# A change to a kernel

A Trainium2 kernel in Tile. Each change is traced through the code before it is run; then its result is given, and at the end why.

## The inputs

From the reference program:

~~~python
D_MODEL = 1024
BATCH = 1
SEQ = 512
DEPTH = 1
N_MEM = 256
A_HEADS = 8
A_HEAD_DIM = 64
A_WIDTH = A_HEADS * A_HEAD_DIM
IDX_HEADS = 8
IDX_DIM = 64
TOPK_MAX = 256
Q_BLOCK = 128
CONV_WIDTH = 512
CONV_K = 3
X_HEADS = 4
X_HEAD_DIM = D_MODEL // X_HEADS
D_FF = 2816
ROPE_THETA = 10000.0
EPS = 1e-6
SPLITS = (A_WIDTH, A_HEAD_DIM, A_HEAD_DIM, IDX_HEADS * IDX_DIM, IDX_DIM, IDX_HEADS,
          CONV_WIDTH, CONV_WIDTH, CONV_WIDTH, D_MODEL, D_MODEL)
IN_WIDTH = (A_WIDTH + 2 * A_HEAD_DIM + IDX_HEADS * IDX_DIM + IDX_DIM + IDX_HEADS
            + 3 * CONV_WIDTH + 2 * D_MODEL)
kernel_name = "hybrid_dsa_shortconv_gated_block"
_drawn_inputs = setup_inputs
def setup_inputs(seed: int = 0) -> dict:
    key = jax.random.key(seed)
    ks = iter(jax.random.split(key, 32))
    def w(shape, fan_in):
        return jax.random.normal(next(ks), (DEPTH,) + shape, jnp.float32) * fan_in ** -0.5
    def gain(n):
        return 1.0 + 0.05 * jax.random.normal(next(ks), (DEPTH, n), jnp.float32)
    x = jax.random.normal(next(ks), (BATCH, SEQ, D_MODEL), jnp.float32)
    mem = jax.random.normal(next(ks), (BATCH, N_MEM, D_MODEL), jnp.float32)
    return {
        "x": x,
        "mem": mem,
        "ffn1_pre_g": gain(D_MODEL),
        "ffn1_post_g": gain(D_MODEL),
        "ffn1_w1": w((D_MODEL, D_FF), D_MODEL),
        "ffn1_w3": w((D_MODEL, D_FF), D_MODEL),
        "ffn1_w2": w((D_FF, D_MODEL), D_FF),
        "mix_pre_g": gain(D_MODEL),
        "mix_post_g": gain(D_MODEL),
        "w_in": w((D_MODEL, IN_WIDTH), D_MODEL),
        "conv_w": w((CONV_K, CONV_WIDTH), CONV_K),
        "w_a_out": w((A_WIDTH, D_MODEL), A_WIDTH),
        "w_b_out": w((CONV_WIDTH, D_MODEL), CONV_WIDTH),
        "w_out": w((D_MODEL, D_MODEL), D_MODEL),
        "mem_g": gain(D_MODEL),
        "xattn_pre_g": gain(D_MODEL),
        "xattn_post_g": gain(D_MODEL),
        "xattn_w_q": w((D_MODEL, D_MODEL), D_MODEL),
        "xattn_w_kv": w((D_MODEL, 2 * D_MODEL), D_MODEL),
        "xattn_w_o": w((D_MODEL, D_MODEL), D_MODEL),
        "ffn2_pre_g": gain(D_MODEL),
        "ffn2_post_g": gain(D_MODEL),
        "ffn2_w1": w((D_MODEL, D_FF), D_MODEL),
        "ffn2_w3": w((D_MODEL, D_FF), D_MODEL),
        "ffn2_w2": w((D_FF, D_MODEL), D_FF),
    }
def setup_inputs(seed=0):
    import zlib
    import numpy as np
    out = dict(_drawn_inputs(seed))
    spreads = {}
    factors = {'ffn2_pre_g': 3.087, 'ffn2_post_g': 4.123}
    for name, (base, spread) in spreads.items():
        noise = np.random.default_rng([zlib.crc32(name.encode()), seed]).standard_normal(out[name].shape)
        drawn = base * np.exp(spread * noise) if base else spread * noise
        out[name] = __import__('jax').numpy.asarray(drawn.astype(out[name].dtype))
    for name, factor in factors.items():
        out[name] = (out[name] * factor).astype(out[name].dtype)
    return out
~~~

## The kernel

This version passes the check below. Parts that the changes do not touch are left out, as marked.

~~~python
from contextlib import ExitStack
import numpy as np
import concourse.bass as bass
import concourse.tile as tile
from concourse import mybir
from concourse.masks import make_identity
F32 = mybir.dt.float32
F32R = mybir.dt.float32r
AF = mybir.ActivationFunctionType
ALU = mybir.AluOpType
AX = mybir.AxisListType
PSUM = bass.MemoryType.PSUM
P = 128
D = 1024
T = 512
NM = 256
KD = D // P
SLABS = (6, 4, 6, 6)
NF = 22
# ... lines 20 to 22 left out
EPS = 1e-6
NEG = -3.0e38
TAKEN = -3.4e38
CUT = -3.2e38
OFF = -1.0e30
# ... lines 28 to 42 stand in the diff
        up = []
        for j in range(j0, j0 + n, 2):
            if j < PLAIN:
                up += [("plain", j), ("plain", j + 1)]
            else:
                up += [("quad", j, 0), ("quad", j, 1)]
# ... lines 49 to 55 stand in the diff
    return ap.bitcast(F32)
class Weights:
    def __init__(self, tc, raw_pool, pool, items):
        self.nc, self.raw_pool, self.pool = tc.nc, raw_pool, pool
        self.items, self.groups, self.jobs, self.where = items, [], [], []
        room = 0
        for n, item in enumerate(items):
            src = item[0]
# ... lines 64 to 94 left out
        self.raw, self.ready, self.held = {}, {}, {}
# ... lines 96 to 109 left out
        _, c, end = self.jobs[j]
        return (2 if isinstance(c, str) else 1) if end is None else -(-(end - c) // PIECE)
    def split(self, src):
        shape = list(src.shape)
        w = int(np.prod(shape[1:]))
        if w <= PIECE:
            t = self.pool.tile([P, 2, w], F32R, tag="s", name="whl", bufs=SLOTS)
            hi, lo = t[:, 0], t[:, 1]
        else:
            hi, lo = (self.pool.tile(shape, F32R, tag="s", name=n, bufs=SLOTS) for n in ("wh", "wl"))
        self.nc.scalar.copy(hi, src)
        self.nc.vector.tensor_sub(lo, src, f32(hi))
        if len(shape) == 3:
            return [(hi[:, i], lo[:, i]) for i in range(shape[1])]
        return [(hi, lo)]
    def prepare(self, j):
        g, c, end = self.jobs[j]
# ... lines 127 to 150 left out
    def unit(self, cols=P):
        j, o = self.where[self.ni]
        left, res = self.items[self.ni][0].shape[1], []
        self.ni += 1
        while left:
            (hi, lo), = self.fetch(j)
            e = min(o + left, hi.shape[1])
            res += [(hi[:, c:c + cols], lo[:, c:c + cols]) for c in range(o, e, cols)]
            left -= e - o
            j, o = j + 1, 0
        return res
# ... lines 162 to 167 left out
    def __init__(self, tc, engine):
        self.tc, self.engine, self.on = tc, engine, False
    def __getattr__(self, name):
        f = getattr(self.engine, name)
        def g(*args, **kwargs):
            ins = f(*args, **kwargs)
            if self.on:
                self.tc.keep_in_program_order(ins)
            return ins
        return g
def build(tc, a, out):
    nc = tc.nc
    vec = InOrder(tc, nc.vector)
    ctx = ExitStack()
    with ctx:
        con = ctx.enter_context(tc.tile_pool(name="con", bufs=1))
        wp = ctx.enter_context(tc.tile_pool(name="wp", bufs=RAW))
        big = ctx.enter_context(tc.tile_pool(name="big", bufs=SLOTS))
        evp = ctx.enter_context(tc.tile_pool(name="evp", bufs=EV))
        sm = ctx.enter_context(tc.tile_pool(name="sm", bufs=1))
        acc = ctx.enter_context(tc.tile_pool(name="acc", bufs=ACC, space=PSUM))
        aux = ctx.enter_context(tc.tile_pool(name="aux", bufs=8 - ACC, space=PSUM))
        def slot(shape, dt, name):
            return big.tile(shape, dt, tag="s", name=name, bufs=SLOTS)
# ... lines 192 to 194 left out
        def rows_of(name, n=KD):
            ts = [slot([P, 2, T], F32, name) for _ in range(n // 2)]
            return [ts[i // 2][:, i % 2] for i in range(n)]
        def ev(shape, dt, name):
            return evp.tile(shape, dt, tag="ev", name=name, bufs=EV)
        def bank(name):
            return acc.tile([P, 512], F32, tag="acc", name=name, bufs=ACC)
        def xbank(name, other=False):
            if other:
                return bank(name)
            return aux.tile([P, 512], F32, tag="aux", name=name, bufs=8 - ACC)
        def early(offset):
            return tc.high_priority(offset=offset)
        ones = con.tile([P, 1], F32, name="ones")
        vec.memset(ones, 1.0)
        warm = con.tile([P, 1], F32, name="warm")
        nc.scalar.activation(warm, ones, AF.Sqrt)
# ... lines 212 to 219 stand in the diff
            if ffn == 2:
                w_in = a["w_in"]
                order += [w_in[0], a["w_vi"]] + [w_in[i] for i in range(1, 9 + 12)]
                order += [a["w_b"][f] for f in range(KD)] + [w_in[21 + f] for f in range(KD)]
                order += [w_in[29 + f] for f in range(GATES)]
                for f in range(KD):
                    order += [w_in[29 + f]] * (f >= GATES) + [a["w_a"][f]]
# ... lines 227 to 246 stand in the diff
            load_x(q, HALVES[0])
        ws.load(3)
        for q in range(4):
            load_x(q, HALVES[1])
        def gain(name, i):
            g = GAINS.index(name)
            return gains[:, g, i:i + 1]
        def split(dst_h, dst_l, src):
            nc.scalar.copy(dst_h, src)
            vec.tensor_sub(dst_l, src, f32(dst_h))
        def split_scaled(dst_h, dst_l, src, s):
            nc.scalar.activation(dst_h, src, AF.Copy, scale=s)
            vec.scalar_tensor_tensor(dst_l, src, s, f32(dst_h), op0=ALU.mult, op1=ALU.subtract)
        def mm3(ps, wh, wl, xh, xl, first, last):
            nc.tensor.matmul(ps, wh, xh, start=first, stop=False)
            nc.tensor.matmul(ps, wh, xl, start=False, stop=False)
            nc.tensor.matmul(ps, wl, xh, start=False, stop=last)
        def product(ps, w, x, sl=FULL, ks=None):
            for k in range(len(w)) if ks is None else ks:
                (wh, wl), t = w[k], x[k]
# ... lines 267 to 282 stand in the diff
                nc.tensor.matmul(ps[:, t:t + 1], total[:, t * P:(t + 1) * P], ones, start=True, stop=True)
            v = sm.tile([P, 4], F32, name="v", bufs=2)[:, :n]
            y = sm.tile([P, 4], F32, name="y", bufs=2)[:, :n]
# ... lines 286 to 294 left out
        def to_rows(r, y, n, scale=1.0):
            ps = xbank("ps_rows")
            for t in range(n):
                nc.tensor.matmul(ps[:, t * P:(t + 1) * P], y[:, t:t + 1].to_broadcast([P, P]), ident,
# ... lines 299 to 347 stand in the diff
            def make(i):
                def f(u, sl):
                    m = cols.get(i, P)
                    if i not in held:
                        held[i] = ws.unit(m)
# ... lines 353 to 396 stand in the diff
            factors = ws.quad()
# ... lines 398 to 405 stand in the diff
            def both(ap):
                return ap.to_broadcast([P, 2, T // 2])
# ... lines 408 to 421 left out
                vec.tensor_sub(o[:, 1], o[:, 1], p5)
            times("t4", p34[:, 1])
# ... lines 424 to 459 stand in the diff
                        pa, pb = bank("pa"), bank("pb")
                        product(pa, ws.unit(), u)
                        product(pb, ws.unit(), u)
# ... lines 463 to 477 stand in the diff
                    th, tl = (slot([P, 2, T], F32R, n) for n in ("hidh", "hidl"))
# ... lines 479 to 509 stand in the diff
        def rotate(pa, pb, n, c0, c1):
            w = c1 - c0
            co, si = cos[:n, c0:c1], sin[:n, c0:c1]
            ts, res = [], []
            for x, z, op, nm in ((pa, pb, ALU.subtract, "ra"), (pb, pa, ALU.add, "rb")):
                t1, t2 = ev([P, T], F32, nm), ev([P, T], F32, "rt")
# ... lines 516 to 524 left out
        def queries(dst, g, c0, ps=None):
# ... lines 526 to 535 left out
        ps = ph[0]
        ah, al, bh, bl = rotate(ps[0:64], ps[64:128], 64, 0, T)
        for r, (hi, lo) in enumerate(((ah, al), (bh, bl), (ah, al), (bh, bl))):
            for dst, c in ((k_idx, 0), (k_att, 32)):
                for x, y_ in ((0, hi), (1, lo)):
# ... lines 541 to 556 stand in the diff
        bt = slot([P, 1024], F32, "bias")
        bias = [bt[:, 0:256], bt[:, 256:512], sm.tile([P, 384], F32, name="bias2"), bt[:, 512:1024]]
# ... lines 559 to 588 left out
        with early(-BEHIND):
            select((1,))
            select((2, 3))
# ... lines 592 to 598 stand in the diff
                p = [t[:, c] for t in pp for c in range(n)]
                mx = sm.tile([P, 4], F32, name="mx", bufs=2)
                ssum = sm.tile([P, 4], F32, name="ssum", bufs=2)
# ... lines 602 to 610 left out
                for hp in range(4):
                    nc.scalar.activation(p[hp][:, :w], p[hp][:, :w], AF.Exp, bias=mx[:, hp:hp + 1], scale=0.125,
                                         accum_out=ssum[:, hp:hp + 1])
                vec.reciprocal(ssum, ssum)
# ... lines 615 to 634 stand in the diff
                yield from attend(j)
        bg = behind()
# ... lines 637 to 641 left out
        yb = []
        for c in range(4):
# ... lines 644 to 650 stand in the diff
            s = ev([P, T], F32, "cv")
            nc.scalar.activation(s, z, AF.Copy, scale=convw[:, c, 2:3])
            for k in (1, 0):
# ... lines 654 to 660 stand in the diff
            vec.tensor_mul(s, s, pb)
# ... lines 662 to 669 stand in the diff
            py = bank("pyb")
            product(py, ws.unit(), yb)
            nc.scalar.copy(mb[f], py)
            step(STEPS[1][f])
        for f in range(KD):
            pg = bank("pgb")
# ... lines 676 to 678 left out
        ga = rows_of("ga", GATES)
# ... lines 680 to 684 left out
        for _ in bg:
# ... lines 686 to 688 left out
        for f in range(KD):
            if f < GATES:
                g = ga[f]
            else:
                pg, g = bank("pga"), ev([P, T], F32, "g")
                product(pg, ws.unit(), u)
                gate(pg, g)
            py = bank("pya")
            product(py, ws.unit(), ot)
            vec.scalar_tensor_tensor(g, g, 1.0, py, op0=ALU.add, op1=ALU.mult)
# ... lines 699 to 708 stand in the diff
            nc.sync.dma_start(mts[q], a["mem"][:, 4 * q:4 * q + 4])
        mt, mrow = new_total()[:, :NM], new_rows()[:, :NM]
        for i in range(KD):
            squares_add(mt, mem[i], i == 0)
        to_rows(mrow, inverse_rms(mt, 2), 2)
        mns = [slot([P, 2, 2, NM], F32R, "mn") for _ in range(4)]
        mn = [(t[:, 0, i], t[:, 1, i]) for t in mns for i in range(2)]
        for i in range(KD):
# ... lines 717 to 740 stand in the diff
            for k2 in range(0, KD, 2):
                for k, (wh, wl) in enumerate(ws.unit(T), start=k2):
                    for mi in range(2):
# ... lines 744 to 746 left out
                        nc.tensor.matmul(pv[mi], ml[:, ms], wh, start=False, stop=k == KD - 1)
            for mi in range(2):
                vx[mi][c] = pair("vx")
# ... lines 750 to 759 stand in the diff
            mx = sm.tile([P, 4], F32, name="xm", bufs=3)
            for t2 in range(2):
                ps = xbank("pxl", t2 == 0)
                for t in range(2):
                    tt = 2 * t2 + t
                    o = ps[:, t * NM:(t + 1) * NM]
                    for d in range(2):
                        f = 2 * hd + d
                        tok = slice(tt * P, (tt + 1) * P)
# ... lines 769 to 804 left out
        for f in range(KD):
            ps = bank("pq")
            product(ps, ws.unit(), u)
            xquery(ps)
# ... lines 809 to 823 stand in the diff
        partly((2, 3), range(0, 4))
# ... lines 825 to 871 stand in the diff
def _layout(inp):
    a = {}
    a["x"] = inp["x"][0].T.reshape(KD, P, T).transpose(1, 0, 2)
    a["mem"] = inp["mem"][0].T.reshape(KD, P, NM).transpose(1, 0, 2)
    a["gains"] = np.stack([inp[g][0].reshape(KD, P).T for g in GAINS], axis=1)
# ... lines 877 to 883 stand in the diff
    def halves(q):
        q = q.reshape(D, 2, 4, 2, 32)
        return [np.ascontiguousarray(q[:, g, :, c]).reshape(D, P) for g in range(2) for c in range(2)]
    keys = np.concatenate([ki[:, :32], ka[:, :32], ki[:, 32:], ka[:, 32:]], axis=1)
    cols = [keys] + halves(qi) + halves(qa)
    for c in range(4):
        cols += [x[:, c * P:(c + 1) * P] for x in (gc, ci, gb)]
    cols += [gbr, ga]
    a["w_in"] = _blocks(np.concatenate(cols, axis=1))
# ... lines 893 to 904 stand in the diff
    ang = (np.arange(T, dtype=np.float32)[None, :] * inv[:, None].astype(np.float32)).astype(np.float64)
    return {"cos": np.tile(np.cos(ang).astype(np.float32), (4, 1)), "sin": np.tile(np.sin(ang).astype(np.float32), (4, 1))}
def kernel(**inputs):
# ... lines 908 to 911 left out
    nc = _bacc.Bacc("TRN2", target_bir_lowering=False, num_devices=1, dynamic_dma_scratch_size=4096)
    aps = {}
# ... lines 914 to 922 stand in the diff
~~~

## The check

Each version is built for the chip and then run in the instruction-level simulator with its race detector on. The run must end, and the outputs must be finite and agree with the reference within bounds. A version can fail by a data race, a semaphore race, a deadlock, NaN or inf, wrong values, a read of memory that it has not written, or a refusal by the build. The simulator fills memory that was never written with NaN and refuses most reads of bytes that still belong to an earlier tile. Tile gives a tile its slot at its first write; tiles of one tag take their slots in the order in which the code first writes them, while other ready work may be reordered; a deadlock over slots is found when the kernel is built.

## Change 1, to the kernel above

~~~diff
--- before.py
+++ after.py
@@ -28,15 +28,18 @@
 UNIT = 1024
 PIECE = 512
 FIRST = 4
-SLOTS, RAW, EV, ACC = 39, 6, 10, 6
+SLOTS, RAW, EV, ACC = 42, 6, 10, 6
 PIECES_AHEAD = 8
 BEHIND, AHEAD, EVAC = 700, 400, 40
 STEPS = ((2, 2, 2, 2), (1, 0, 1, 0, 1, 0, 1, 0), (1, 1, 1, 1, 0, 2, 1, 1), (1,) * 8)
 GATES = 8
 GAINS = ["ffn1_pre_g", "ffn1_post_g", "mix_pre_g", "mix_post_g", "mem_g",
          "xattn_pre_g", "xattn_post_g", "ffn2_pre_g", "ffn2_post_g"]
+POST = ["ffn1_post_g", "mix_post_g", "xattn_post_g", "ffn2_post_g"]
 FULL = slice(0, T)
 HALVES = (slice(0, T // 2), slice(T // 2, T))
+PARTS = [(c, t) for c in range(2) for t in range(T // P)]
+COLS = (slice(0, D // 2), slice(D // 2, D))
 def ffn_plan():
     plan, down, j0 = [], [], 0
     for s, n in enumerate(SLABS):
@@ -49,7 +52,7 @@
         for i, x in enumerate(up):
             plan.append(x)
             plan += down[i * len(down) // len(up):(i + 1) * len(down) // len(up)]
-        down = [("down", s, f) for f in range(KD)]
+        down = [("down", s, f) for f in PARTS]
         j0 += n
     return plan
 def f32(ap):
@@ -212,8 +215,8 @@
         ident = con.tile([P, P], F32, name="ident")
         make_identity(nc, ident)
         gains = con.tile([P, len(GAINS), KD], F32, name="gains")
-        ht = [slot([P, 2, T], F32, "h") for _ in range(KD // 2)]
-        h = [ht[i // 2][:, i % 2] for i in range(KD)]
+        xts = [slot([P, 2, T], F32, "x") for _ in range(KD // 2)]
+        x0 = [xts[i // 2][:, i % 2] for i in range(KD)]
         order = []
         for ffn in (1, 2):
             up, down = a[f"up{ffn}"], a[f"down{ffn}"]
@@ -227,20 +230,20 @@
                 for w in ("w_out", "w_k", "w_v", "w_q", "w_o"):
                     order += [a[w][f] for f in range(KD)]
             ends = np.cumsum((0,) + SLABS)
-            def rows_down(f, s):
-                return down[f][:, ends[s] * P:ends[s + 1] * P]
-            for x in ffn_plan():
-                if x[0] == "plain":
-                    order += [up[x[1], :, c] for c in (0, 1)]
-                elif x[0] == "quad":
-                    order.append((up[x[1]:x[1] + 2, :, x[2]], "quad", x[2], up[x[1]:x[1] + 2, :, 1]))
-                else:
-                    order.append(rows_down(x[2], x[1]))
-            order += [rows_down(f, len(SLABS) - 1) for f in range(KD)]
-        ws = Weights(tc, wp, big, [x if isinstance(x, tuple) else (x, "") for x in order])
+            def across(c, s):
+                return [down[11 * c + k] for k in range(ends[s] // 2, ends[s + 1] // 2)]
+            for p in ffn_plan():
+                if p[0] == "plain":
+                    order += [up[p[1], :, c] for c in (0, 1)]
+                elif p[0] == "quad":
+                    order.append((up[p[1]:p[1] + 2, :, p[2]], "quad", p[2], up[p[1]:p[1] + 2, :, 1]))
+                elif p[2][1] == 0:
+                    order += across(p[2][0], p[1])
+            order += across(0, len(SLABS) - 1) + across(1, len(SLABS) - 1)
+        ws = Weights(tc, wp, big, [w if isinstance(w, tuple) else (w, "") for w in order])
         nc.sync.dma_start(gains, a["gains"])
         def load_x(q, sl):
-            nc.sync.dma_start(ht[q][:, :, sl], a["x"][:, 2 * q:2 * q + 2, sl])
+            nc.sync.dma_start(xts[q][:, :, sl], a["x"][:, 2 * q:2 * q + 2, sl])
         load_x(0, HALVES[0])
         ws.load(1)
         for q in range(1, 4):
@@ -267,16 +270,13 @@
                 mm3(ps, wh, wl, t[0][:, sl], t[1][:, sl], k == 0, k == len(w) - 1)
         def root_next(after):
             nc.scalar.activation(warm, after, AF.Sqrt, scale=0.0)
-        def squares_add(total, src, first, due=None):
+        def squares_add(total, src, first):
             if first:
                 nc.scalar.activation(total, src, AF.Square)
             else:
                 sq = ev([P, T], F32, "sq")[:, :src.shape[-1]]
                 nc.scalar.activation(sq, src, AF.Square)
-                if due is None:
-                    vec.tensor_add(total, total, sq)
-                else:
-                    due.append((total, total, sq))
+                vec.tensor_add(total, total, sq)
         def inverse_rms(total, n):
             ps = xbank("ps_stat")
             for t in range(n):
@@ -299,49 +299,115 @@
                                  start=True, stop=True)
             nc.scalar.activation(r, ps[:, :n * P], AF.Copy, scale=scale)
         def new_rows():
-            return sm.tile([P, T], F32, name="rows", bufs=2)
+            return sm.tile([P, T], F32, name="rows")
         def new_u():
             return [pair("u") for _ in range(KD)]
         def new_total():
-            return sm.tile([P, T], F32, name="total", bufs=2)
-        def squares(total, sl):
-            for i in range(KD):
-                squares_add(total[:, sl], h[i][:, sl], i == 0)
-        def update(fg, post, rows, pre, u, sl):
-            for i in range(KD):
-                t = ev([P, T], F32, "t")[:, :sl.stop - sl.start]
-                vec.scalar_tensor_tensor(t, fg[i][:, sl], gain(post, i), rows[:, sl], op0=ALU.mult, op1=ALU.mult)
-                vec.tensor_add(h[i][:, sl], h[i][:, sl], t)
-                split_scaled(u[i][0][:, sl], u[i][1][:, sl], h[i][:, sl], gain(pre, i))
-        def crossing(fg, total, scale, post, pre, tail, head):
-            u, total2 = new_u(), new_total()
-            rows, rows2 = new_rows(), new_rows()
-            def post_rows(n):
-                to_rows(rows[:, HALVES[n]], inverse_rms(total[:, HALVES[n]], 2), 2, scale=scale)
-            def pre_rows(n):
-                to_rows(rows2[:, HALVES[n]], inverse_rms(total2[:, HALVES[n]], 2), 2)
-            for f in tail:
-                f(HALVES[0])
-            tail[0](HALVES[1])
+            return sm.tile([P, T], F32, name="total")
+        h = []
+        def load_h():
+            for t in range(T // P):
+                h.append(slot([P, D], F32, "h"))
+                nc.sync.dma_start(h[t], a["xt"][t])
+        def inverse(v, y, e, scale):
+            nc.scalar.activation(e, v, AF.Sqrt)
+            vec.reciprocal(y, e)
+            vec.tensor_mul(e, y, v)
+            vec.scalar_tensor_tensor(e, e, -0.5 * scale, y, op0=ALU.mult, op1=ALU.mult)
+            vec.scalar_tensor_tensor(y, e, 1.5 * scale, y, op0=ALU.add, op1=ALU.mult)
+        class Outputs:
+            def __init__(self, post, scale):
+                self.post, self.scale, self.f = POST.index(post), scale, []
+                self.sums = sm.tile([P, 2, 2, 4], F32, name="sums", bufs=2)
+                self.stat = sm.tile([P, 2, 3, 4], F32, name="stat", bufs=2)
+            def start(self):
+                self.f = [slot([P, D], F32, "f") for _ in range(T // P)]
+                self.wide = slot([P, D], F32, "wide")
+                nc.sync.dma_start(self.wide, a["wide"][self.post].to_broadcast([P, D]))
+            def add(self, c, t, ps, first=False):
+                if not self.f:
+                    self.start()
+                o = self.f[t][:, COLS[c]]
+                if first:
+                    nc.scalar.copy(o, ps)
+                else:
+                    vec.tensor_add(o, o, ps)
+            def square(self, n, c, t, src):
+                part, v = self.sums[:, n, c, t:t + 1], self.stat[:, n, 0, t:t + 1]
+                nc.scalar.activation(ev([P, T], F32, "sq"), src, AF.Square, accum_out=part)
+                if c == 0:
+                    vec.tensor_scalar(v, part, 1.0 / D, EPS, op0=ALU.mult, op1=ALU.add)
+                else:
+                    vec.scalar_tensor_tensor(v, part, 1.0 / D, v, op0=ALU.mult, op1=ALU.add)
+            def end(self, c, t, ps):
+                if self.f:
+                    self.add(c, t, ps)
+                    o = self.f[t][:, COLS[c]]
+                    self.square(0, c, t, o)
+                    vec.tensor_mul(o, o, self.wide[:, COLS[c]])
+            def only(self, c, t, ps):
+                if not self.f:
+                    self.start()
+                self.square(0, c, t, ps)
+                vec.tensor_mul(self.f[t][:, COLS[c]], ps, self.wide[:, COLS[c]])
+            def factor(self, n, t, scale):
+                v, y, e = (self.stat[:, n, i, t:t + 1] for i in range(3))
+                inverse(v, y, e, scale)
+                return y
+            def settle(self, t):
+                y = self.factor(0, t, self.scale)
+                for c, cols in enumerate(COLS):
+                    vec.scalar_tensor_tensor(h[t][:, cols], self.f[t][:, cols], y, h[t][:, cols],
+                                             op0=ALU.mult, op1=ALU.add)
+                    self.square(1, c, t, h[t][:, cols])
+                return self.factor(1, t, 1.0)
+            def settle_last(self, t):
+                y = self.factor(0, t, self.scale)
+                for cols in COLS:
+                    o = self.f[t][:, cols]
+                    vec.scalar_tensor_tensor(o, o, y, h[t][:, cols], op0=ALU.mult, op1=ALU.add)
+                    nc.sync.dma_start(out[t][:, cols], o)
+            def turn(self, ys, n, pre, u, us=None):
+                hs = []
+                for i in range(2):
+                    t, y = 2 * n + i, ys[i]
+                    hs.append([ev([P, T], F32, "hn") for _ in COLS])
+                    for c, cols in enumerate(COLS):
+                        nc.scalar.activation(hs[i][c], h[t][:, cols], AF.Copy, scale=y)
+                for k2 in range(0, KD, 2):
+                    ps = xbank("pu").rearrange("p (k t) -> p k t", k=2)
+                    for k in range(2):
+                        r = slice((k2 + k) % 4 * P, ((k2 + k) % 4 + 1) * P)
+                        for i in range(2):
+                            nc.tensor.transpose(ps[:, k, i * P:(i + 1) * P], hs[i][(k2 + k) // 4][:, r], ident)
+                    for k in range(2):
+                        g, (uh, ul) = gain(pre, k2 + k), (v[:, HALVES[n]] for v in u[k2 + k])
+                        if us is None:
+                            split_scaled(uh, ul, ps[:, k], g)
+                            continue
+                        w = us[k2 + k][:, HALVES[n]]
+                        nc.scalar.activation(w, ps[:, k], AF.Copy, scale=g)
+                        split(uh, ul, w)
+        def crossing(outputs, part, pre, head, us=None):
+            u = new_u()
+            def products(n):
+                for t in (2 * n, 2 * n + 1):
+                    for c in range(2):
+                        part(c, t)
+            products(0)
             with early(AHEAD):
-                post_rows(0)
-                update(fg, post, rows, pre, u, HALVES[0])
-            for f in tail[1:]:
-                f(HALVES[1])
-            head[0](u, HALVES[0])
+                ys = [outputs.settle(t) for t in (0, 1)]
+            products(1)
             with early(AHEAD):
-                post_rows(1)
-            head[1](u, HALVES[0])
-            update(fg, post, rows, pre, u, HALVES[1])
-            squares(total2, HALVES[0])
-            for f in head[2:]:
+                outputs.turn(ys, 0, pre, u, us)
+            for f in head:
                 f(u, HALVES[0])
-            pre_rows(0)
+            with early(AHEAD):
+                ys = [outputs.settle(t) for t in (2, 3)]
+                outputs.turn(ys, 1, pre, u, us)
             for f in head:
                 f(u, HALVES[1])
-            squares(total2, HALVES[1])
-            pre_rows(1)
-            return u, rows2
+            return u
         def heads(n, cols=()):
             ps = [bank("ph") for _ in range(n)]
             held, cols = {}, dict(cols)
@@ -353,44 +419,41 @@
                     product(ps[i][:m, sl], held[i], u, sl=sl)
                 return f
             return ps, [make(i) for i in range(n)]
-        def tails(x, finish, n):
-            held = {}
-            def make(f):
-                def g(sl, *due):
-                    if f not in held:
-                        held[f] = ws.unit()
-                    ps = bank("pf")[:, :sl.stop - sl.start]
-                    product(ps, held[f], x, sl=sl)
-                    finish(ps, f, sl, *due)
-                return g
-            return [make(f) for f in range(KD - n, KD)]
-        def right_factors(pre, rows):
-            res = {n: [slot([P, 2, 2, T // 2], F32R, "r" + n) for _ in range(2)]
-                   for n in ("11", "21", "t1", "t2", "22", "t3", "t4")}
-            us = {(q, r): slot([P, 2, T], F32, "us") for q in range(2) for r in (0, 1)}
+        def right_factors(u, us, rows=None, pre=None):
+            names = ("11", "21", "t1", "t3", "t2", "22", "t4")
+            tiles = {n: [slot([P, 2, 2, T // 2], F32R, "r" + n) for _ in range(2)]
+                     for n in names if n[0] == "t" or rows is not None}
+            res = {n: [(t[:, 0, i], t[:, 1, i]) for t in ts for i in range(2)] for n, ts in tiles.items()}
+            if rows is None:
+                for n, r, c in (("11", 0, 0), ("21", 1, 0), ("22", 1, 1)):
+                    res[n] = [tuple(v[:, HALVES[c]] for v in u[4 * r + k]) for k in range(4)]
             def scaled(q, r, sl):
                 for i in range(2):
                     k = 4 * r + 2 * q + i
-                    vec.scalar_tensor_tensor(us[q, r][:, i, sl], h[k][:, sl], gain(pre, k), rows[:, sl],
+                    vec.scalar_tensor_tensor(us[2 * r + q][:, i, sl], x0[k][:, sl], gain(pre, k), rows[:, sl],
                                              op0=ALU.mult, op1=ALU.mult)
             def put(n, q, src):
-                split(res[n][q][:, 0], res[n][q][:, 1], src)
+                split(tiles[n][q][:, 0], tiles[n][q][:, 1], src)
             for r in range(2):
                 for q in range(2):
-                    scaled(q, r, HALVES[0])
-                    put(("11", "21")[r], q, us[q, r][:, :, HALVES[0]])
+                    if rows is not None:
+                        scaled(q, r, HALVES[0])
+                        put(("11", "21")[r], q, us[2 * r + q][:, :, HALVES[0]])
             yield res
             for q in range(2):
                 for r in range(2):
-                    scaled(q, r, HALVES[1])
-            b = [{f"{r + 1}{c + 1}": us[q, r][:, :, HALVES[c]] for r in range(2) for c in range(2)} for q in range(2)]
-            for n, op, x, y in (("t1", "sub", "12", "11"), ("t3", "sub", "12", "22"), ("t2", "sub", "t1", "22"),
+                    if rows is not None:
+                        scaled(q, r, HALVES[1])
+            b = [{f"{r + 1}{c + 1}": us[2 * r + q][:, :, HALVES[c]] for r in range(2) for c in range(2)}
+                 for q in range(2)]
+            for n, op, v, w in (("t1", "sub", "12", "11"), ("t3", "sub", "12", "22"), ("t2", "sub", "t1", "22"),
                                 ("22", None, None, None), ("t4", "add", "21", "t2")):
                 for q in range(2):
                     if op:
                         b[q][n] = ev([P, 2, T // 2], F32, n)
-                        getattr(vec, "tensor_" + op)(b[q][n], b[q][x], b[q][y])
-                    put(n, q, b[q][n])
+                        getattr(vec, "tensor_" + op)(b[q][n], b[q][v], b[q][w])
+                    if n in tiles:
+                        put(n, q, b[q][n])
             yield
         def quad(right):
             o = slot([P, 4, T // 2], F32, "o")
@@ -398,8 +461,8 @@
             def times(name, ps):
                 wh, wl = next(factors)
                 for k in range(4):
-                    c, t = slice(k * P, (k + 1) * P), right[name][k // 2]
-                    mm3(ps, wh[:, c], wl[:, c], t[:, 0, k % 2], t[:, 1, k % 2], k == 0, k == 3)
+                    c, t = slice(k * P, (k + 1) * P), right[name][k]
+                    mm3(ps, wh[:, c], wl[:, c], t[0], t[1], k == 0, k == 3)
                 return ps
             def banks(name):
                 return bank(name).rearrange("p (a t) -> p a t", a=2)
@@ -424,36 +487,49 @@
             with early(EVAC):
                 vec.tensor_add(o[:, 1:3], o[:, 1:3], p34)
             return o.rearrange("p (j a) t -> p j (a t)", j=2)
-        def ffn(pre, u, ph, rows):
-            total, fg = new_total(), []
+        def by_token(ps, t, x, w):
+            tok = slice(t * P, (t + 1) * P)
+            for k, ((wh, wl), (xh, xl)) in enumerate(zip(w, x)):
+                nc.tensor.matmul(ps, xh[:, tok], wh, start=k == 0, stop=False)
+                nc.tensor.matmul(ps, xh[:, tok], wl, start=False, stop=False)
+                nc.tensor.matmul(ps, xl[:, tok], wh, start=False, stop=k == len(w) - 1)
+        def wide_units(n):
+            return [w for _ in range(n) for w in ws.unit(T)]
+        def tokens_down(hids):
+            held = {}
+            def product(s, c, t):
+                if (s, c) not in held:
+                    if s < len(SLABS) - 1:
+                        held.clear()
+                    held[s, c] = wide_units(SLABS[s] // 2)
+                ps = bank("pf")
+                by_token(ps, t, hids[s], held[s, c])
+                return ps
+            return product
+        def ffn(outputs, u, us, ph, rows=None, pre=None):
             hids = [[] for _ in SLABS]
             slab = [s for s, n in enumerate(SLABS) for _ in range(n)]
             sa = None
-            factors = right_factors(pre, rows)
+            factors = right_factors(u, us, rows, pre)
             right = next(factors)
             def gate(j, pa, pb):
                 t = pair("hid")
                 with early(EVAC):
                     ga, gb = ev([P, T], F32, "ga"), ev([P, T], F32, "gb")
-                    vec.tensor_mul(ga, pa, rows)
-                    nc.scalar.activation(ga, ga, AF.Silu)
-                    vec.tensor_mul(gb, pb, rows)
-                    vec.tensor_mul(gb, gb, ga)
+                    if rows is None:
+                        nc.scalar.activation(ga, pa, AF.Silu)
+                        vec.tensor_mul(gb, pb, ga)
+                    else:
+                        vec.tensor_mul(ga, pa, rows)
+                        nc.scalar.activation(ga, ga, AF.Silu)
+                        vec.tensor_mul(gb, pb, rows)
+                        vec.tensor_mul(gb, gb, ga)
                     split(*t, gb)
                 hids[slab[j]].append(t)
-            def finish(ps, f, sl, due=None, s=len(SLABS) - 1):
-                if s == 0 and not fg:
-                    fg.extend(rows_of("fg"))
-                with early(EVAC):
-                    if s == 0:
-                        nc.scalar.copy(fg[f][:, sl], ps)
-                    else:
-                        vec.tensor_add(fg[f][:, sl], fg[f][:, sl], ps)
-                    if s == len(SLABS) - 1:
-                        squares_add(total[:, sl], fg[f][:, sl], f == 0, due)
-            for x in ffn_plan():
-                if x[0] == "plain":
-                    j = x[1]
+            by_tokens = tokens_down(hids)
+            for p in ffn_plan():
+                if p[0] == "plain":
+                    j = p[1]
                     if j < 2:
                         gate(j, ph[2 * j], ph[2 * j + 1])
                     else:
@@ -463,15 +539,16 @@
                         gate(j, pa, pb)
                     if j == MORE:
                         next(factors)
-                elif x[0] == "down":
-                    ps = bank("pf")
-                    product(ps, ws.unit(), hids[x[1]])
-                    finish(ps, x[2], FULL, s=x[1])
-                elif x[2] == 0:
+                elif p[0] == "down":
+                    s, (c, t) = p[1:]
+                    ps = by_tokens(s, c, t)
+                    with early(EVAC):
+                        outputs.add(c, t, ps, s == 0)
+                elif p[2] == 0:
                     sa = quad(right)
                     with early(EVAC):
                         nc.scalar.activation(sa, sa, AF.Silu)
-                        if x[1] == NF - 2:
+                        if p[1] == NF - 2:
                             root_next(sa[:, 1, T - 1:])
                 else:
                     o = quad(right)
@@ -479,31 +556,35 @@
                     with early(EVAC):
                         vec.tensor_mul(o, o, sa)
                         split(th, tl, o)
-                    hids[slab[x[1]]] += [(th[:, i], tl[:, i]) for i in range(2)]
-            return fg, total, tails(hids[-1], finish, KD)
+                    hids[slab[p[1]]] += [(th[:, i], tl[:, i]) for i in range(2)]
+            def part(c, t):
+                ps = by_tokens(len(SLABS) - 1, c, t)
+                with early(EVAC):
+                    outputs.end(c, t, ps)
+            return part
         u = new_u()
         total, rows = new_total(), new_rows()
         ph, head = heads(4)
         for sl in HALVES:
             for i in range(KD):
-                split_scaled(u[i][0][:, sl], u[i][1][:, sl], h[i][:, sl], gain("ffn1_pre_g", i))
+                split_scaled(u[i][0][:, sl], u[i][1][:, sl], x0[i][:, sl], gain("ffn1_pre_g", i))
                 if i % 2 and sl == HALVES[0]:
                     ws.ahead((i + 1) // 2)
             for f in head:
                 f(u, sl)
-            squares(total, sl)
+            for i in range(KD):
+                squares_add(total[:, sl], x0[i][:, sl], i == 0)
             to_rows(rows[:, sl], inverse_rms(total[:, sl], 2), 2)
-        fg, total, tail = ffn("ffn1_pre_g", u, ph, rows)
+        outputs = Outputs("ffn1_post_g", 0.5)
+        us = [slot([P, 2, T], F32, "us") for _ in range(4)]
+        part = ffn(outputs, u, us, ph, rows, "ffn1_pre_g")
+        load_h()
         ph, head = heads(4, {1: 72})
-        u, rows = crossing(fg, total, 0.5, "ffn1_post_g", "mix_pre_g", tail, head)
-        rows2 = new_total()
-        vec.tensor_mul(rows2, rows, rows)
+        u = crossing(outputs, part, "mix_pre_g", head)
         cs = slot([P, 2, T], F32, "cs")
         cos, sin = cs[:, 0], cs[:, 1]
         nc.sync.dma_start(cos, a["cos"])
         nc.sync.dma_start(sin, a["sin"])
-        vec.tensor_mul(cos, cos, rows)
-        vec.tensor_mul(sin, sin, rows)
         q_idx = [t[:, c] for t in [slot([P, 2, 384], F32R, "qi") for _ in range(4)] for c in range(2)]
         q_att = [t[c] for t in [pair("qa") for _ in range(4)] for c in range(2)]
         k_idx, k_att = (slot([P, 2, T], F32R, n) for n in ("ki", "ka"))
@@ -541,16 +622,14 @@
                     (nc.sync, nc.gpsimd)[r % 2].dma_start(f32(dst[32 * r:32 * r + 32, x]), f32(y_[c:c + 32]))
         queries(q_idx, 0, P, [ph[2][:, P:], ph[3][:, P:]])
         vi = ev([P, T], F32, "vi")
-        vec.tensor_mul(vi[:72], ph[1][:72], rows[:72])
+        nc.scalar.copy(vi[:72], ph[1][:72])
         ps = xbank("pvt")
         for t in range(4):
             nc.tensor.transpose(ps[:, t * 72:(t + 1) * 72], vi[:72, t * P:(t + 1) * P], ident[:72, :72])
         pv = ps[:, :288].rearrange("p (t c) -> p t c", t=4)
-        vh, vl = (sm.tile([P, 9 * 64], F32R, name=n) for n in ("vh", "vl"))
-        for v in (vh, vl):
-            nc.gpsimd.memset(f32(v), 0.0)
-        inner = [v[:, 64:].rearrange("p (t c) -> p t c", t=4)[:, :, :64] for v in (vh, vl)]
-        split(inner[0], inner[1], pv[:, :, 0:64])
+        vv = sm.tile([P, 4, 3, 64], F32R, name="vv")
+        split(vv[:, :, 0], vv[:, :, 1], pv[:, :, 0:64])
+        nc.scalar.copy(vv[:, :, 2], pv[:, :, 0:64])
         wi = sm.tile([P, 4, 8], F32, name="wi")
         vec.tensor_scalar(wi, pv[:, :, 64:72], float(np.float32(8 ** -0.5)) * 0.125, None, op0=ALU.mult)
         queries(q_idx, 1, P)
@@ -592,7 +671,7 @@
         ot = [pair("ot") for _ in range(4)]
         def attend(j):
             w = width[j]
-            po = None
+            o = ev([P, T], F32, "o")
             for par in range(2):
                 n = 1024 // max(w, 256)
                 pp = [slot([P, n, 1024 // n], F32, "p") for _ in range(-(-4 // n))]
@@ -615,20 +694,23 @@
                 for hp in range(4):
                     nc.scalar.activation(p[hp][:, :w], p[hp][:, :w], AF.Copy, scale=ssum[:, hp:hp + 1])
                 yield
-                if po is None:
-                    po = bank("po")
+                po = bank("po")
                 for i in range(j + 1):
                     pt = xbank("ppt", i % 3 == 0)
                     for hp in range(4):
                         nc.tensor.transpose(pt[:, hp * P:(hp + 1) * P], p[hp][:, i * P:(i + 1) * P], ident)
                     th, tl = ev([P, T], F32R, "pth"), ev([P, T], F32R, "ptl")
                     split(th, tl, pt)
-                    c = slice(128 * i + 64 * (1 - par), 128 * i + 64 * (1 - par) + P)
-                    mm3(po, vh[:, c], vl[:, c], th, tl, par == 0 and i == 0, par == 1 and i == j)
+                    both = vv.rearrange("p t c d -> p t (c d)")[:, i, 64 * par:64 * par + P]
+                    nc.tensor.matmul(po, both, th, start=i == 0, stop=False)
+                    nc.tensor.matmul(po, both, tl, start=False, stop=i == j)
+                mine, other = slice(64 * par, 64 * par + 64), slice(64 - 64 * par, 128 - 64 * par)
+                nc.scalar.copy(o[mine], po[other])
+                vec.tensor_add(o[mine], o[mine], po[mine])
                 yield
             tok = slice(j * P, (j + 1) * P)
             for hp in range(4):
-                split(ot[hp][0][:, tok], ot[hp][1][:, tok], po[:, hp * P:(hp + 1) * P])
+                split(ot[hp][0][:, tok], ot[hp][1][:, tok], o[:, hp * P:(hp + 1) * P])
             yield
         def behind():
             for j in range(4):
@@ -644,7 +726,7 @@
             pg, pc = bank("pgc"), bank("pci")
             product(pg, ws.unit(), u)
             t = ev([P, T], F32, "gc")
-            vec.tensor_mul(t, pg, rows2)
+            nc.scalar.copy(t, pg)
             product(pc, ws.unit(), u)
             z = ev([P, T], F32, "z")
             vec.tensor_mul(z, t, pc)
@@ -654,7 +736,6 @@
                 o = 2 - k
                 vec.scalar_tensor_tensor(s[:, o:], z[:, :T - o], convw[:, c, k:k + 1], s[:, o:],
                                                op0=ALU.mult, op1=ALU.add)
-            vec.tensor_mul(s, s, rows)
             pb = bank("pgb")
             product(pb, ws.unit(), u)
             step(STEPS[0][c])
@@ -662,8 +743,7 @@
             yb.append(pair("yb"))
             split(*yb[c], s)
         def gate(pg, g):
-            vec.tensor_mul(g, pg, rows)
-            nc.scalar.activation(g, g, AF.Tanh, scale=0.5)
+            nc.scalar.activation(g, pg, AF.Tanh, scale=0.5)
             return g
         mb = rows_of("mb")
         for f in range(KD):
@@ -699,10 +779,6 @@
             vec.tensor_add(g, g, mb[f])
             m.append(pair("m"))
             split_scaled(*m[f], g, 0.5)
-        total = new_total()
-        def finish(ps, f, sl):
-            nc.scalar.copy(fg[f][:, sl], ps)
-            squares_add(total[:, sl], fg[f][:, sl], f == 0)
         mts = [slot([P, 4, NM], F32, "mem") for _ in range(2)]
         mem = [t[:, i] for t in mts for i in range(4)]
         for q in range(2):
@@ -717,24 +793,22 @@
             t = ev([P, T], F32, "mt")[:, :NM]
             vec.scalar_tensor_tensor(t, mem[i], gain("mem_g", i), mrow, op0=ALU.mult, op1=ALU.mult)
             split(*mn[i], t)
-        fg = rows_of("fg")
-        for f in range(KD):
-            ps = bank("pf")
-            product(ps, ws.unit(), m)
-            finish(ps, f, FULL)
-        rows = new_rows()
-        to_rows(rows, inverse_rms(total, 4), 4)
+        outputs = Outputs("mix_post_g", 1.0)
+        for c in range(2):
+            w = wide_units(KD // 2)
+            for t in range(T // P):
+                ps = bank("pf")
+                by_token(ps, t, m, w)
+                outputs.only(c, t, ps)
         kxs = [slot([P, 2, 2, NM], F32R, "kx") for _ in range(4)]
         kx = [t[:, :, i] for t in kxs for i in range(2)]
         for f in range(KD):
             ps = bank("pkx")[:, :NM]
             product(ps, ws.unit(), mn, sl=slice(0, NM))
             split(kx[f][:, 0], kx[f][:, 1], ps)
-        u, total = new_u(), new_total()
-        update(fg, "mix_post_g", rows, "xattn_pre_g", u, FULL)
-        squares(total, FULL)
-        rows = new_rows()
-        to_rows(rows, inverse_rms(total, 4), 4)
+        u = new_u()
+        for n in range(2):
+            outputs.turn([outputs.settle(t) for t in (2 * n, 2 * n + 1)], n, "xattn_pre_g", u)
         vx = [[None, None], [None, None]]
         for c in range(2):
             pv = [bank("pvx") for _ in range(2)]
@@ -750,10 +824,8 @@
                 split(*vx[mi][c], pv[mi])
         qx, at = [], []
         def xquery(ps):
-            t = ev([P, T], F32, "xq")
-            vec.tensor_mul(t, ps, rows)
             qx.append(pair("xq"))
-            split(*qx[-1], t)
+            split(*qx[-1], ps)
         def xhead(hd):
             p = slot([P, 4, NM], F32, "xp")
             ssum = sm.tile([P, 4], F32, name="xs", bufs=3)
@@ -809,15 +881,18 @@
             if f % 2 == 1:
                 for hd in range(f // 2, -1, -1):
                     next(gens[hd], None)
-        fg = rows_of("fg")
-        total = new_total()
-        pf, w = [], []
-        def partly(fs, ks):
-            for f in fs:
-                if f == len(pf):
+        outputs = Outputs("xattn_post_g", 1.0)
+        w, pf = [wide_units(KD // 2)], []
+        def partly(ts, ks):
+            for t in ts:
+                if t == len(pf):
                     pf.append(bank("pf"))
-                    w.append(ws.unit())
-                product(pf[f], w[f], at, ks=ks)
+                tok = slice(t * P, (t + 1) * P)
+                for k in ks:
+                    (wh, wl), (xh, xl) = w[0][k], at[k]
+                    nc.tensor.matmul(pf[t], xh[:, tok], wh, start=k == 0, stop=False)
+                    nc.tensor.matmul(pf[t], xh[:, tok], wl, start=False, stop=False)
+                    nc.tensor.matmul(pf[t], xl[:, tok], wh, start=False, stop=k == KD - 1)
         partly((0, 1), range(0, 4))
         next(gens[3])
         next(gens[2])
@@ -825,47 +900,25 @@
         partly((0, 1), range(4, 6))
         next(gens[3])
         partly((2, 3), range(4, 6))
-        for f in range(4):
-            product(pf[f], w[f], at, ks=range(6, 8))
-            finish(pf[f], f, FULL)
-        tail = tails(at, finish, 4)
+        def part(c, t):
+            if c == 0:
+                partly((t,), range(6, 8))
+                outputs.only(0, t, pf[t])
+                return
+            if len(w) == 1:
+                w.append(wide_units(KD // 2))
+            ps = bank("pf")
+            by_token(ps, t, at, w[1])
+            outputs.only(1, t, ps)
         ph, head = heads(4)
-        u, rows = crossing(fg, total, 1.0, "xattn_post_g", "ffn2_pre_g", tail, head)
-        fg, total, tail = ffn("ffn2_pre_g", u, ph, rows)
-        rows = new_rows()
-        def close(n, tiles):
-            sl = HALVES[n]
-            for i in tiles[::2]:
-                ts = [(j, ev([P, T], F32, "t")[:, :T // 2]) for j in (i, i + 1)]
-                for j, t in ts:
-                    vec.scalar_tensor_tensor(t, fg[j][:, sl], gain("ffn2_post_g", j), rows[:, sl],
-                                             op0=ALU.mult, op1=ALU.mult)
-                for j, t in ts:
-                    vec.tensor_add(t, t, h[j][:, sl])
-                    nc.sync.dma_start(out[j][:, sl], t)
-        for f in tail:
-            f(HALVES[0])
-        vec.on = True
-        due = []
-        def ends(fs):
-            for f in fs:
-                tail[f](HALVES[1], due)
-                while len(due) > (f < KD - 1):
-                    vec.tensor_add(*due.pop(0))
-        ends(range(0, 2))
-        y = inverse_rms(total[:, HALVES[0]], 2)
-        to_rows(rows[:, HALVES[0]], y, 2, scale=0.5)
-        ends(range(2, 5))
-        close(0, range(0, 2))
-        ends(range(5, 7))
-        close(0, range(2, 4))
-        ends(range(7, 8))
-        close(0, range(4, 6))
-        y = inverse_rms(total[:, HALVES[1]], 2)
-        to_rows(rows[:, HALVES[1]], y, 2, scale=0.5)
-        close(0, range(6, 8))
-        close(1, range(KD))
-        vec.on = False
+        uss = [slot([P, 2, T], F32, "us") for _ in range(4)]
+        u = crossing(outputs, part, "ffn2_pre_g", head, [uss[k // 2][:, k % 2] for k in range(KD)])
+        outputs = Outputs("ffn2_post_g", 0.5)
+        part = ffn(outputs, u, uss, ph)
+        for c, t in PARTS:
+            part(c, t)
+            if c == 1:
+                outputs.settle_last(t)
 def _blocks(w, nk=None):
     k, n = w.shape
     return w.reshape(k // P, P, n // P, P).transpose(2, 1, 0, 3).reshape(n // P, P, k)
@@ -877,7 +930,6 @@
     a["conv_w"] = inp["conv_w"][0].reshape(3, 4, P).transpose(2, 1, 0)
     for n in (1, 2):
         a[f"up{n}"] = np.stack([_blocks(inp[f"ffn{n}_w1"][0]), _blocks(inp[f"ffn{n}_w3"][0])], axis=2)
-        a[f"down{n}"] = _blocks(inp[f"ffn{n}_w2"][0])
     w = inp["w_in"][0]
     cuts = np.cumsum((0, 512, 64, 64, 512, 64, 8, 512, 512, 512, 1024, 1024))
     qa, ka, va, qi, ki, wi, gb, gc, ci, ga, gbr = (w[:, s:e] for s, e in zip(cuts[:-1], cuts[1:]))
@@ -893,12 +945,14 @@
     a["w_vi"] = np.concatenate([va, wi], axis=1).reshape(KD, P, 72).transpose(1, 0, 2).reshape(P, KD * 72)
     a["w_a"] = _blocks(inp["w_a_out"][0])
     a["w_b"] = _blocks(inp["w_b_out"][0])
-    a["w_out"] = _blocks(inp["w_out"][0])
     a["w_q"] = _blocks(inp["xattn_w_q"][0])
     a["w_k"] = _blocks(inp["xattn_w_kv"][0][:, :D])
-    wv = inp["xattn_w_kv"][0][:, D:]
-    a["w_v"] = wv.reshape(4, 2, P, 2, 512).transpose(3, 0, 2, 1, 4).reshape(8, P, UNIT)
-    a["w_o"] = _blocks(inp["xattn_w_o"][0])
+    for n, w in (("w_out", inp["w_out"][0]), ("w_v", inp["xattn_w_kv"][0][:, D:]), ("w_o", inp["xattn_w_o"][0]),
+                 ("down1", inp["ffn1_w2"][0]), ("down2", inp["ffn2_w2"][0])):
+        k = w.shape[0] // (2 * P)
+        a[n] = w.reshape(k, 2, P, 2, T).transpose(3, 0, 2, 1, 4).reshape(2 * k, P, UNIT)
+    a["xt"] = inp["x"][0].reshape(T // P, P, D)
+    a["wide"] = np.stack([inp[g] for g in POST])
     return {k: np.ascontiguousarray(v) for k, v in a.items()}
 def _tables():
     inv = np.float32(10000.0) ** (-np.arange(0, 64, 2, dtype=np.float32) / np.float32(64))
@@ -914,9 +968,8 @@
     for name, v in arrays.items():
         ap = nc.dram_tensor(f"in_{name}", v.shape, F32, kind="ExternalInput").ap()
         aps[name] = ap
-    out = nc.dram_tensor("out", (KD, P, T), F32, kind="ExternalOutput").ap()
+    out = nc.dram_tensor("out", (T // P, P, D), F32, kind="ExternalOutput").ap()
     with tile.TileContext(nc) as tc:
         build(tc, aps, out)
     r = _run(nc, [{f"in_{k}": v for k, v in arrays.items()}], core_ids=[0])
-    y = np.asarray(r.results[0]["out"]).reshape(D, T)
-    return np.ascontiguousarray(y.T)[None]
+    return np.asarray(r.results[0]["out"]).reshape(1, T, D)
~~~

### Trace

1. The hunks, in order.
 - `SLOTS` goes from 39 to 42; `RAW`, `EV`, `ACC` stay 6, 10, 6. `POST`, `PARTS`, `COLS` are added, and "down" plan entries become (c, t).
 - `x0` over `xts` replaces `h`; `across` orders `down` by column half.
 - `squares_add` loses `due`.
 - `rows` and `total` in `sm` lose `bufs=2`. `load_h`, `Outputs` (`sums`, `stat`, `f`, `wide`) and a new `crossing` come in.
 - `right_factors` can take its factors from `u`.
 - `by_token`, `wide_units`, `tokens_down` are new; `ffn` returns `part`.
 - `vh`/`vl` become `vv`; `attend` takes a `po` bank per parity and sums into `o`.
 - Row scalings leave the conv, gates, `xquery` and cos/sin.
 - `w_out`, `w_o` and both `down` weights get a new layout; the output is token-major.

2. Values of `vv`: does the stationary slice hold the right blocks? `vv` is [P, 4, 3, 64] with hi, lo, hi. For par 0, `64 * par:64 * par + P` is 0:128, hi then lo. For par 1 it is 64:192, lo then hi. `mine` is 0:64 for par 0 and 64:128 for par 1, so the hi product sits in `mine` and the lo product in `other`. `nc.scalar.copy(o[mine], po[other])` writes before `vec.tensor_add(o[mine], o[mine], po[mine])`, and Tile orders the pair. The add has one PSUM input. All three blocks are written by `split` and `nc.scalar.copy` beforehand. Closed.

3. `by_token`: is the order of the weight units the order of use? `a[n]` is reshaped as (k, 2, P, 2, T), transposed (3, 0, 2, 1, 4), so entry 11c+k holds rows 2k and 2k+1 of column half c. For slab 0, `across(c, 0)` gives k = 0..2, three items of 1024 columns, and `wide_units(3)` with `ws.unit(T)` yields six [P, 512] blocks, matching six hidden tiles. For the last slab, ends 16 to 22 give k = 8..10, again three. Both halves are queued at the end and `held` is not cleared there. The product's output is 512 fp32, one bank. Closed.

4. `Outputs`: who writes `stat` before `factor` reads it? `square` with c = 0 writes `v` by `tensor_scalar`, c = 1 adds. `PARTS` runs c = 0 over t = 0..3, then c = 1. In `crossing`, t = 0 gets c = 0 then c = 1, then t = 1, before `settle(0)`. `e` and `y` are written in `inverse` before use. In `ffn`, `f[t]` halves are first written with `s == 0` by `nc.scalar.copy`; `wide` comes from DRAM, shape (1, D) broadcast to [P, D]. `h` is filled by `load_h` before the first `settle`. All reads have a writer under that name.

5. `turn`: is the transposed block the right one? k = 5 uses `hs[i][1]` and columns 128:256, which is feature block 5. `ps` is one aux bank viewed as [P, 2, 256]; each transpose writes 128 columns. `split_scaled` reads PSUM once and `dst_h` from SBUF, a legal pair on VectorE. Right.

6. Slots: do 42 cover ffn2? Once `us` has been consumed, `h` 4, `u` 8 (the 11, 21, 22 views point into it), `f` plus `wide` 5 and t1..t4 8 make 25. The old version held `h` 4, `fg` 4 and seven factors of 2, or 22. The increase is 3, as is the rise of `SLOTS`. No slot cycle is shown by these lines, though the fetch-ahead lines are left out.

7. Space: does the rise fit? A slot is [P, 2, T] F32, 2 × 512 × 4 = 4096 bytes. 42 × 4096 = 172032. An `ev` tile is 2048, and 10 make 20480. For `wp`, the tile() line is left out; `UNIT = 1024`, and items such as `w_in[0]` are 1024 columns wide, so a raw group of one unit is 4096 bytes and six are 24576. Sum: 217088.

8. The `sm` pool: `rows` 2048, `total` 2048, `vv` 4 × 3 × 64 × 4 = 3072, `bias2` 384 × 4 = 1536, together 8704. The running sum is 225792. Small tiles (`sums`, `stat`, `wi`, `v`, `y`, `mx`, `ssum`, `xm`, `xs`) come to about 900 at 32-byte padding. `con` holds `ident` 512, `gains` 9 × 8 × 4 = 288, `ones` and `warm` 64, and `convw` 64, so roughly 900 more. The total is near 227500 bytes.

9. The limit: the Trainium skill's SBUF page gives 224 KiB active per partition, less the DMA-descriptor scratch, normally 16 KiB. `dynamic_dma_scratch_size=4096` sets that scratch to 4 KiB if it counts bytes per partition, leaving 220 KiB = 225280. Slots, raw, `ev` and four `sm` tiles alone already reach 225792, 512 over, before `con`.

10. Does the same sum admit the passing version? 39 × 4096 = 159744, plus 24576 and 20480 is 204800. `sm` there is 4 × 2048 + 2 × 2304 + 1536 = 14336, giving 219136, plus about 1500 of small tiles, near 220600. That is below 225280 with about 4.6 KiB spare. The change adds 12288 for slots, gives back 4096 for `rows`/`total` and 1536 for `vh`/`vl`, and adds 320 for `sums` and `stat`: net +6976, more than the spare.

11. Could the raw tile be smaller? At 2048 bytes the passing version would need about 208300, below the roughly 212,800 that the ordinary 16 KiB scratch leaves, so the reduced scratch would have no purpose. That supports 4096, though the deciding line is not printed.

12. Forecast: the data flow of steps 2 to 5 closes, and slot demand matches the new count. The place met first is allocation, on every schedule: the pools exceed the partition by about 2 KiB, so a refusal at build for lack of SBUF is expected. The uncertainty is the unprinted raw tile and the exact reserve.

Verdict before the run: the build refuses it (chance of passing: 36 in 100).

### Result

The version was refused by the build.

~~~text
ValueError: Not enough space for pool "sm" with 9.625 kb per partition, max_allocated=0 in MemoryType.SB. There was 6.9375 kb per partition left
  Pool allocated at kernel.py:190
  line 973, in kernel: build(tc, aps, out)
  line 185, in build: with ctx:
~~~

## Trying a fix

Steps 9 and 10 found this: pool "sm" needs 9.625 kb, 9856 bytes, with 6.9375 kb, 7104 bytes, left, so 2752 must go. `SLOTS` = 42 set it off; sharing storage inside `sm` between tiles never live together keeps the 42 that step 6 justifies.

~~~diff
--- before.py
+++ after.py
@@ -300,5 +300,5 @@
             nc.scalar.activation(r, ps[:, :n * P], AF.Copy, scale=scale)
         def new_rows():
-            return sm.tile([P, T], F32, name="rows")
+            return sm.tile([P, T], F32, tag="rows", name="rows", bufs=1)
         def new_u():
             return [pair("u") for _ in range(KD)]
@@ -628,5 +628,5 @@
             nc.tensor.transpose(ps[:, t * 72:(t + 1) * 72], vi[:72, t * P:(t + 1) * P], ident[:72, :72])
         pv = ps[:, :288].rearrange("p (t c) -> p t c", t=4)
-        vv = sm.tile([P, 4, 3, 64], F32R, name="vv")
+        vv = sm.tile([P, 4, 3, 64], F32R, tag="rows", name="vv", bufs=1)
         split(vv[:, :, 0], vv[:, :, 1], pv[:, :, 0:64])
         nc.scalar.copy(vv[:, :, 2], pv[:, :, 0:64])
@@ -635,5 +635,5 @@
         queries(q_idx, 1, P)
         bt = slot([P, 1024], F32, "bias")
-        bias = [bt[:, 0:256], bt[:, 256:512], sm.tile([P, 384], F32, name="bias2"), bt[:, 512:1024]]
+        bias = [bt[:, 0:256], bt[:, 256:512], new_total()[:, :384], bt[:, 512:1024]]
         width = [256, 256, 384, 512]
         for j in range(4):
~~~

Sharing `rows` with `vv` saves 2048 bytes and placing `bias2` in `total` saves 1536, so `sm` falls to 6272 of 7104. The order ffn1, attention, memory normalisation separates the lifetimes: `for _ in bg` ends attention before `mt` and `mrow`. The main risk is a slot deadlock hidden by the allocation error, because `wide_units` holds six weight blocks in ffn2 that step 6 did not count, and the fetch-ahead lines are left out. Chance of passing: 60 in 100.

The patched version deadlocked.

~~~text
DeadlockException: Deadlock detected!
Tile wraw_11269 (needed by I-11270, InstDMACopy from kernel.py::109) is waiting for a slot of tag 'wraw' (without tag= or offset=, a tile's tag is its name) of pool 'wp' (bufs=6); all of that tag's slots are held by wraw_10981, wraw_11014, wraw_11142, wraw_11176, wraw_11207, wraw_11245.
Tile wl_11272 (needed by I-11274, InstTensorTensor from kernel.py::124) is waiting for a slot of tag 's' of pool 'big' (bufs=42); all of that tag's slots are held by f_9248, f_9249, f_9250, f_9251, h_3391, h_3393, h_3395, h_3397, hidh_10059, hidh_10354, hidh_10639, hidh_10954, hidh_11264, hidl_10060, hidl_10355, hidl_10640, hidl_10955, hidl_11265, rt1_8753, rt1_8754, rt2_8757, rt2_8758, rt3_8755, rt3_8756, rt4_8759, rt4_8760, u_8165, u_8166, u_8167, u_8168, u_8169, u_8170, u_8171, u_8172, wh_11145, wh_11178, wh_11212, wh_11271, wide_9252, wl_11146, wl_11179, wl_11213.
[cut]
~~~

### A second try, on top of the first

The first cause was right: the allocation fault is gone, and a slot deadlock that it hid shows. The message, cut at its end, fills all 42 slots of tag 's': `f` and `wide` 5, `h` 4, the t factors 8, `u` 8, five hidden pairs 10, weights 7; `wl_11272` waits. In `ffn_plan` the spread formula puts the downs of slab 2 after the six entries of slab 3 as 1, 1, 2, 1, 1, 2. So the three units of column half 1, six slots, and likely the six `hids[2]` slots stay live across the last quad pair, whose factors and outputs find no room. `by_token` with `PARTS` set this off: one column half's weights now serve four downs. A repair can finish each half together; emitting four downs after entries 1 and 3 does so without more space.

~~~diff
--- before.py
+++ after.py
@@ -52,5 +52,6 @@
         for i, x in enumerate(up):
             plan.append(x)
-            plan += down[i * len(down) // len(up):(i + 1) * len(down) // len(up)]
+            if i % 2:
+                plan += down[4 * (i // 2):4 * (i // 2) + 4]
         down = [("down", s, f) for f in PARTS]
         j0 += n
~~~

Four downs need no further 's' slot once their six weight slots are there, so both halves end before the last pair and twelve slots return: 41 drops to 29. `across` follows the plan, so weight order still matches use, and every slab has at least four entries, so all eight downs are emitted. The risk is the left-out fetch-ahead taking slots ahead of `o`, and later phases or numeric checks not yet reached. Chance of passing: 66 in 100.

The patched version passed the check.

The run confirms that both repairs together end the refusal and the deadlock in the check; the version was not run on a chip. It is a cure: `sm` shares bytes between disjoint lifetimes, and the four downs of a column half now run together, with no up entry between them. Both halves end before the last pair only where the next slab has six entries: slab 1 has four, so the second half of slab 0 follows its last entry. It gives up the even spread of downs among the up entries. "Four downs need no further 's' slot" is false for slab 0, where `start` takes five for `f` and `wide`, and slab 1 has four weight slots per half, not six. The 9856 and 7104 bytes of the first try come from the message, not from steps 9 and 10. The lines that fetch weights ahead are left out, so it is the passing run, not the count of 29, that shows that 42 slots suffice.

## Why change 1 failed

The first rule, that all SBUF pools open together must fit one partition, comes from the first message. Pools open in the order `con`, `wp`, `big`, `evp`, `sm`, so growth of `big` is charged against `sm`. Three more slots add 12288 bytes, and net growth is 6976. The earlier kernel had 4224 bytes spare, which protected its larger `sm`.

The second rule is that, in the order of first writes, a tag needs enough slots for a new tile and all earlier tiles whose last use has to wait for that tile's first write. Before the change a down took one unit and used it up, so no unit already in use was kept across a quad pair. With `by_token` the units of a column half live until its fourth down, beside the hidden tiles they multiply.

On a chip. The build refuses this version, so no program exists and nothing reaches a chip.

The trace in hindsight. Steps 7 to 10 decided the refusal: the pools were added in bytes and the net growth of 6976 was set against the spare. The size was low: step 12's "by about 2 KiB" is 2752 bytes, 2.69 KiB, step 10's "about 4.6 KiB spare" is 4224 bytes, and step 8's "about 900" for the small tiles of `sm` is 1152. Steps 7 and 11 rested on a left-out raw tile and step 9 on the scratch reading; the message fits both. Step 5's "reads PSUM once" holds for the VectorE instruction, whose operand pair is legal, but not for all of `split_scaled`: it reads `src` in the ScalarE activation and again in `scalar_tensor_tensor`.

Step 6 missed the second fault. Its 25 slots leave out the hidden tiles of two slabs and the six weight slots of a column half, so comparing 25 with 22 could not show that 42 suffices. Step 12's "slot demand matches the new count" is false for the same reason. The first repair kept all 42 and the build still deadlocked; the patched version passed with 42 because it changed the order of the downs.

To carry over. When a change raises the count of a shared slot tag, add every pool of the partition in bytes and compare the net growth with the earlier spare. Then count the live tiles of that tag at the fullest point of the plan, weights held for several products included.
